# A change to a kernel

A Trainium2 kernel in Tile. Each change is traced through the code before it is run; then its result is given, and at the end why.

## The inputs

From the reference program:

~~~python
D_MODEL = 2048
BATCH = 1
SEQ = 256
DEPTH = 1
CHUNK = 64
CONV_W = 3
D_CONV = D_MODEL
N_HEADS = 16
N_KV_HEADS = 4
HEAD_DIM = 128
GROUP = N_HEADS // N_KV_HEADS
D_ATTN = N_HEADS * HEAD_DIM
D_KV = N_KV_HEADS * HEAD_DIM
IDX_HEADS = 16
IDX_DIM = 64
IDX_W_SCALE = (IDX_HEADS * IDX_DIM) ** -0.5
TOPK_MAX = 256
Q_BLOCK = 128
D_FF = 5632
ALPHA = (2.0 * DEPTH) ** 0.25
BETA = (8.0 * DEPTH) ** -0.25
LN_EPS = 1e-5
N_MOD = 6
_IN_SIZES = (D_CONV, D_CONV, D_CONV,
             D_ATTN, D_KV, D_KV,
             IDX_HEADS * IDX_DIM, IDX_DIM, IDX_HEADS,
             D_MODEL, D_MODEL)
D_IN = sum(_IN_SIZES)
kernel_name = "hybrid_shortconv_dsa_convffn_deepnorm_adaln"
_first_inputs = setup_inputs
_narrow_inputs = setup_inputs
~~~

The reference program's inputs, by name, type and shape:

~~~text
x: float32 [1, 256, 2048]
c: float32 [1, 2048]
w_cond: float32 [1, 2048, 12288]
b_cond: float32 [1, 12288]
w_in: float32 [1, 2048, 14416]
conv_a: float32 [1, 3, 2048]
idx_kn_g: float32 [1, 64]
idx_kn_b: float32 [1, 64]
w_a: float32 [1, 2048, 2048]
w_b: float32 [1, 2048, 2048]
w_o: float32 [1, 2048, 2048]
ln1_g: float32 [1, 2048]
ln1_b: float32 [1, 2048]
w_up: float32 [1, 2048, 11264]
conv_f: float32 [1, 3, 5632]
w_down: float32 [1, 5632, 2048]
ln2_g: float32 [1, 2048]
ln2_b: float32 [1, 2048]
~~~

## The kernel

This version passes the check below. Parts that the changes do not touch are left out, as marked.

~~~python
from contextlib import ExitStack
import numpy as np
import concourse.bass as bass
import concourse.tile as tile
from concourse import mybir
from concourse._compat import with_exitstack
from concourse.masks import make_identity
F32 = mybir.dt.float32
F32R = mybir.dt.float32r
AF = mybir.ActivationFunctionType
ALU = mybir.AluOpType
AX = mybir.AxisListType
P = 128
D = 2048
S = 256
KB = D // P
NT = S // P
G4 = 4
DFF = 5632
NFF = DFF // P
FF1 = 24
HEADS, KVH, HD = 16, 4, 128
IH, IDIM = 16, 64
TOPK = 64
CHUNK = 64
EPS = 1e-5
ALPHA = 2.0 ** 0.25
LOGIT_SCALE = HD ** -0.5
IDX_SCALE = (IH * IDIM) ** -0.5
NEG = -3.0e38
TAKEN = -3.3e38
OFF = -1.0e37
NSEG = 16
SEGS = ((0, 2, 4, 10, 512), (2, 4, 0, 10, 512), (0, 4, 10, 16, 512), (4, 8, 0, 16, 512),
        (8, 16, 0, 8, 256), (8, 12, 8, 16, 512), (12, 16, 8, 16, 512))
AHEAD = 3
LOADS = 4
SMALL_BLOCKS = 6
SMALL = 10
C_B, C_C, C_H, C_Q, C_K, C_V, C_QI, C_KI, C_GA, C_GB = (
    0, 2048, 4096, 6144, 8192, 8704, 9216, 10240, 10320, 12368)
class Step:
    def __init__(self, src, mm, after, width, cond, hold, by_hand):
        self.src, self.mm, self.after, self.width = src, mm, after, width
        self.cond, self.hold, self.by_hand = cond, hold, by_hand
        self.r = self.w = None
class Load:
    def __init__(self, src, width, use, small=False):
        self.src, self.width, self.use, self.small = src, width, use, small
@with_exitstack
def hybrid_block(ctx: ExitStack, tc: tile.TileContext, t, out):
    nc = tc.nc
    PSUM = bass.MemoryType.PSUM
    const = ctx.enter_context(tc.tile_pool(name="const", bufs=1))
    wts = ctx.enter_context(tc.tile_pool(name="wts", bufs=1))
    acts = ctx.enter_context(tc.tile_pool(name="acts", bufs=1))
    tmp = ctx.enter_context(tc.tile_pool(name="tmp", bufs=1))
    psum = ctx.enter_context(tc.tile_pool(name="psum", bufs=1, space=PSUM))
    stream = []
    def step(src, mm=None, after=None, width=D, cond=0.0, hold=None, by_hand=False):
        s = Step(src, mm, after, width, cond, hold, by_hand)
        stream.append(s)
        return s
    def do(f, *a):
        stream.append(lambda: f(*a))
    def mark():
        m = object()
        stream.append(m)
        return m
    def row(ap, n0, n):
        return bass.AP(tensor=ap.tensor, offset=ap.offset + n0, ap=[[0, P], [1, n]])
    def act(name, dt=F32):
        return acts.tile([P, G4, S], dt, tag="act", bufs=25, name=name)
    def rows_tile(name):
        return acts.tile([P, NT, 512], F32, tag="act", bufs=25, name=name)
    def t1k(name):
        return tmp.tile([P, S], F32, tag="t1k", bufs=5, name=name)
    def bank(name):
        return psum.tile([P, 512], F32, tag="mm", bufs=5, name=name)
    def abank(name):
        return psum.tile([P, 512], F32, tag="at", bufs=3, name=name)
    def raw(src, width=D):
        r = wts.tile([P, D], F32, tag="raw", bufs=LOADS, name="raw")
        nc.sync.dma_start(r[:, :width], src)
        return r
    def upper(s, r):
        n = s.width
        hi = wts.tile([P, D], F32R, tag="hi", bufs=4, name="hi")
        nc.scalar.copy(hi[:, :n], r[:, :n])
        s.r, s.w = r, (hi,)
    def lower(s):
        n, r, (hi,) = s.width, s.r, s.w
        lo = wts.tile([P, D], F32R, tag="lo", bufs=4, name="lo")
        nc.vector.tensor_sub(lo[:, :n], r[:, :n], hi[:, :n].bitcast(F32))
        s.w = hi, lo
    def split(hi, lo, x):
        nc.scalar.copy(hi, x)
        nc.vector.tensor_sub(lo, x, hi.bitcast(F32))
    class Split:
        def __init__(self, name):
            self.name, self.tiles = name, []
        def pair(self, b):
            if b // 2 == len(self.tiles):
                self.tiles.append(acts.tile([P, 2, 2, S], F32R, tag="act", bufs=25, name=f"{self.name}{b}"))
            return self.tiles[b // 2]
        def parts(self, b):
            x = self.pair(b)
            return x[:, b % 2, 0, :], x[:, b % 2, 1, :]
        def both(self, b):
            return self.pair(b)[:, b % 2].rearrange("p a b -> p (a b)")
    def wstat(ps, w, x, m=P):
        hi, lo = w
        for k in range(KB):
            wh, wl = hi[:, k * m:(k + 1) * m], lo[:, k * m:(k + 1) * m]
            nc.tensor.matmul(ps, wh, x.both(k), start=k == 0, stop=k == KB - 1, skip_group_check=True)
            nc.tensor.matmul(ps[:, :S], wl, x.parts(k)[0], start=False, stop=k == KB - 1, skip_group_check=True)
    def total(dst, ps):
        nc.scalar.copy(dst, ps[:, S:])
        yield 2
        nc.vector.tensor_add(dst, dst, ps[:, :S])
    def xstat(ps, w, x, b0, n, first=False, last=False):
        s = slice(n * P, (n + 1) * P)
        hi, lo = w
        for i in range(G4):
            xh, xl = x.parts(b0 + i)
            o = slice(i * 512, (i + 1) * 512)
            a, z = first and i == 0, last and i == G4 - 1
            nc.tensor.matmul(ps, xh[:, s], hi[:, o], start=a, stop=False, skip_group_check=True)
            nc.tensor.matmul(ps, xh[:, s], lo[:, o], start=False, stop=False, skip_group_check=True)
            nc.tensor.matmul(ps, xl[:, s], hi[:, o], start=False, stop=z, skip_group_check=True)
    def xstat_halves(pair, w, x, b0, n, first=False, last=False):
        s = slice(n * P, (n + 1) * P)
        hi, lo = w
        for c, ps in enumerate(pair):
# ... lines 135 to 142 left out
            if last:
                yield c
    def row_of(cols, dst, g0=0):
        for g, x in enumerate(dst, g0):
            ps = abank("row")
            for i in range(4):
                k = 4 * g + i
                nc.tensor.transpose(ps[:, i * P:(i + 1) * P], cols[:, k:k + 1].to_broadcast([P, P]), ident)
            nc.scalar.copy(x, ps)
    def flat(x):
        return x.rearrange("p a b -> p (a b)")
    ends_, sides = [], []
    def spawn(work, threads=sides):
        threads.append([work, 1])
    def beside(work, *a):
        do(lambda: spawn(work(*a)))
    def hop(phase):
        for threads in (ends_, sides):
            for th in list(threads):
                if th[1] == phase:
                    try:
                        th[1] = next(th[0])
                    except StopIteration:
                        threads.remove(th)
    def drain():
        while ends_ or sides:
            for phase in (1, 2, 3):
                hop(phase)
    const_mhalf = const.tile([P, 1], F32)
    c_col = const.tile([P, KB], F32)
    ident = const.tile([P, P], F32)
    c_b = tmp.tile([P, D], F32, tag="row", name="c_b")
    bcond = const.tile([P, 6, KB], F32)
    mod = const.tile([P, 6, KB], F32)
    half_sums = const.tile([P, 2, 2], F32)
    conv_a = const.tile([P, KB, 3], F32)
    conv_f = const.tile([P, NFF, 3], F32)
    ln1 = const.tile([P, 2, KB], F32)
    idx_gb = const.tile([P, 2, 2], F32)
    mhalf = const_mhalf
    def dot(p, k):
        def use(r):
            nc.vector.scalar_tensor_tensor(
                r, r, 1.0, c_b, op0=ALU.mult, op1=ALU.mult, accum_out=mod[:, p, k:k + 1])
            if p > 1 and k == KB - 1:
                nc.vector.tensor_add(mod[:, p], mod[:, p], bcond[:, p])
        return Load(t["w_cond"][p * KB + k], D, use)
    later = [(p, k) for p in (2, 3, 4, 5) for k in range(KB)]
    def conditioned(p):
        stream.append(p)
    def later_dot():
        return dot(*later.pop(0))
    u = Split("u")
    xt = {}
    def xload(g, a=0, b=G4):
        if g not in xt:
            xt[g] = act(f"xt{g}")
        nc.sync.dma_start(xt[g][:, a:b], t["x_t"][g][:, a:b])
    def modulate(k):
        g, i = divmod(k, G4)
        hi, lo = u.parts(k)
        shift, scale = mod[:, 0, k:k + 1], mod[:, 1, k:k + 1]
        x = xt[g][:, i, :]
        nc.scalar.activation(hi, x, AF.Identity, scale=scale, bias=shift)
        if k > 0:
            nc.scalar.activation(x, x, AF.Identity, scale=scale, bias=shift)
            nc.gpsimd.tensor_sub(lo, x, hi.bitcast(F32))
    def half_dot(p, k, h):
        def use(r):
            nc.vector.scalar_tensor_tensor(
                r, r, 1.0, c_b[:, h * 1024:(h + 1) * 1024], op0=ALU.mult, op1=ALU.mult,
                accum_out=half_sums[:, p, h:h + 1])
        return Load(t["w_cond"][p * KB + k][:, h * 1024:(h + 1) * 1024], 1024, use, True)
    def half_sum(k):
        nc.vector.tensor_add(half_sums[:, :, 0], half_sums[:, :, 0], bcond[:, :2, k])
        nc.vector.tensor_add(mod[:, :2, k], half_sums[:, :, 0], half_sums[:, :, 1])
    def modulated(k):
        g, i = divmod(k, G4)
        small = k < SMALL_BLOCKS
        items = [half_dot(p, k, h) for p in range(2) for h in range(2)] if small else [dot(0, k), dot(1, k)]
        if i == 2 and g < 3:
            items.insert(0, lambda: xload(g + 1))
        def make():
            yield 2
            modulate(k)
        def end():
            if small:
                half_sum(k)
            else:
                nc.vector.tensor_add(mod[:, :2, k], mod[:, :2, k], bcond[:, :2, k])
            spawn(make())
        return items + [end]
    qi, kT, q = [act(f"qi{g}") for g in range(2)], act("kT"), [act(f"q{g}") for g in range(4)]
    vt = rows_tile("v")
    cc, ch = [[rows_tile(f"{x}{g}") for g in range(4)] for x in ("cc", "ch")]
    dst = qi + [kT, vt] + q + [x for pair in zip(cc, ch) for x in pair]
    assert len(dst) == NSEG
    by_token = [3, *range(8, NSEG)]
    def seg_blocks(ps, w, k, i, n, c, first, last):
        hi, lo = w
        xh, xl = u.parts(k)
        a = slice(i * n + c * P, i * n + (c + 1) * P)
        nc.tensor.matmul(ps, hi[:, a], xh, start=first, stop=False, skip_group_check=True)
        nc.tensor.matmul(ps, hi[:, a], xl, start=False, stop=False, skip_group_check=True)
        nc.tensor.matmul(ps, lo[:, a], xh, start=False, stop=last, skip_group_check=True)
    def seg_tokens(ps, w, k0, k1, n, first=True, last=True):
        hi, lo = w
        for m in range(NT):
            s = slice(m * P, (m + 1) * P)
            for k in range(k0, k1):
                xh, xl = u.parts(k)
                a = slice((k - k0) * n, (k - k0 + 1) * n)
                nc.tensor.matmul(ps[m], xh[:, s], hi[:, a], start=first and k == k0, stop=False)
                nc.tensor.matmul(ps[m], xh[:, s], lo[:, a], start=False, stop=False)
                nc.tensor.matmul(ps[m], xl[:, s], hi[:, a], start=False, stop=last and k == k1 - 1)
    def seg_unit(sg, j, w, ps):
        k0, k1, u0, _, n = SEGS[sg]
        if u0 + j * n // 512 in by_token:
            f = [ps[0], ps[1]] if n == 512 else [ps[0][:, :256], ps[0][:, 256:]]
            seg_tokens(f, w, k0, k1, n)
            return
        for c in range(n // P):
            for k in range(k0, k1):
                seg_blocks(ps[c // 2][:, c % 2 * S:(c % 2 + 1) * S], w, k, k - k0, n, c, k == k0, k == k1 - 1)
    def seg_end(sg, j, ps):
        k0, _, u0, _, n = SEGS[sg]
        x = dst[u0 + j * n // 512]
        for h, p in enumerate(ps):
            if n == 256 and u0 + j * n // 512 in by_token:
                y, p = x[:, :, j % 2 * 256:(j % 2 + 1) * 256], p.rearrange("p (a b) -> p a b", a=2)
            else:
                b = h if n == 512 else j % 2
                y = flat(x)[:, b * 512:(b + 1) * 512]
            if k0 == 0:
                nc.scalar.copy(y, p)
            else:
                nc.vector.tensor_add(y, y, p)
    made = [2]
    def blocks(to):
        items = [x for k in range(made[0], to) for x in modulated(k)]
        made[0] = max(to, made[0])
        return items
    def segment(sg, to, each=None, cond=0.0, late=1):
        k0, k1, u0, u1, n = SEGS[sg]
        num = (u1 - u0) * 512 // n
        items, n0 = blocks(to), 0
        for j in range(num):
            ps = []
            def mm(w, j=j, ps=ps):
                ps += [bank("s") for _ in range(n // 256)]
                seg_unit(sg, j, w, ps)
            def after(j=j, ps=ps):
                seg_end(sg, j, ps)
                return
                yield
            step(t[f"w_s{sg}"][j], mm, after, (k1 - k0) * n, cond)
            n1 = len(items) * (j + 1) // (num - late)
            stream.extend(items[n0:n1])
            n0 = n1
            if each:
                each(j)
    lead_ps = []
    def lead_mm(k, w):
        hi, lo = w
        for j in range(4):
            if k == 0:
                lead_ps.append([(bank if 2 * j + i < 5 else abank)("lead") for i in range(2)])
            ps = lead_ps[j]
            a = slice(j * 512, (j + 1) * 512)
            if j in by_token:
                seg_tokens(ps, (hi[:, a], lo[:, a]), k, k + 1, 512, k == 0, k == 1)
                continue
            for c in range(4):
                seg_blocks(ps[c // 2][:, c % 2 * S:(c % 2 + 1) * S], w, k, j, 512, c,
                           k == 0 and c % 2 == 0, k == 1)
    def lead_split(r, w, j):
        a = slice(j * 512, (j + 1) * 512)
        nc.scalar.copy(w[0][:, a], r[:, a])
        nc.vector.tensor_sub(w[1][:, a], r[:, a], w[0][:, a].bitcast(F32))
    def first():
        nc.sync.dma_start(c_col, t["c"])
        nc.scalar.activation(c_col, c_col, AF.Silu)
        make_identity(nc, ident)
        nc.vector.memset(mhalf, -0.5)
        nc.vector.memset(idx_gb, 0.0)
        cond = [flat(act("cond")) for _ in range(4)]
        for i in range(3):
            nc.sync.dma_start(cond[i], t["w_c0"][i // 2][:, i % 2 * 1024:(i % 2 + 1) * 1024])
        xload(0, 0, 1)
        nc.sync.dma_start(bcond, t["b_cond"])
        for h in range(2):
            nc.sync.dma_start(cond[3][:, h * 512:(h + 1) * 512], t["w_c0"][1][:, 1024 + h * 512:1536 + h * 512])
        r = wts.tile([P, D], F32, tag="raw", bufs=LOADS, name="raw")
        for j in range(4):
            nc.sync.dma_start(r[:, j * 512:(j + 1) * 512], t["w_l"][0][:, j * 512:(j + 1) * 512])
        xload(0, 1, G4)
        ps = abank("cond")
        for i in range(4):
            for k in range(8 * (i % 2), 8 * (i % 2) + 8):
                nc.tensor.matmul(ps[:, i // 2:i // 2 + 1], cond[i][:, k % 8 * P:(k % 8 + 1) * P], c_col[:, k:k + 1],
                                 start=k == 0, stop=k == KB - 1, skip_group_check=True)
            if i < 3:
                for g in ((0,), (1,), (2, 3))[i]:
                    row_of(c_col, [c_b[:, g * 512:(g + 1) * 512]], g)
        w = [[wts.tile([P, D], F32R, tag=x, bufs=4, name=x) for x in ("hi", "lo")] for _ in range(2)]
        nc.vector.tensor_scalar_add(bcond[:, 1:3], bcond[:, 1:3], 1.0)
        nc.vector.tensor_scalar_add(bcond[:, 4:], bcond[:, 4:], 1.0)
        nc.vector.tensor_add(mod[:, :2, 0], ps[:, :2], bcond[:, :2, 0])
        modulate(0)
        x, (xh, xl) = xt[0][:, 0, :], u.parts(0)
        xm = t1k("xm")
        nc.vector.tensor_scalar(xm, x, mod[:, 1, 0:1], mod[:, 0, 0:1], op0=ALU.mult, op1=ALU.add)
        lead_split(r, w[0], 0)
        nc.vector.tensor_sub(xl, xm, xh.bitcast(F32))
        leads.extend([r, w])
    leads = []
    def second():
        r, w = leads[:2]
        for j in range(1, 4):
            lead_split(r, w[0], j)
        lead_mm(0, w[0])
    def third(q):
        w = leads[1]
        modulate(1)
        for j in range(4):
            lead_split(q, w[1], j)
        lead_mm(1, w[1])
    def lead_ends():
        for j in range(4):
            for h in range(2):
                nc.scalar.copy(flat(dst[j])[:, h * 512:(h + 1) * 512], lead_ps[j][h])
    def constants():
        nc.sync.dma_start(conv_a, t["conv_a"])
        nc.sync.dma_start(conv_f, t["conv_f"])
        nc.sync.dma_start(ln1, t["ln1_cols"])
        for j in range(2):
            nc.sync.dma_start(idx_gb[64 * j:64 * j + 64, j, :], t["idx_gb"])
    do(first)
    do(second)
    stream.extend(half_dot(p, 1, h) for p in range(2) for h in range(2))
    do(half_sum, 1)
    stream.append(Load(t["w_l"][1], D, third))
    stream.extend(["split", "split"])
    stream.extend(blocks(3))
    do(lead_ends)
    segment(0, 4, late=2)
    segment(1, 5)
    do(constants)
    segment(2, 8)
    def conv3(dst, x, w):
        for j in (1, 2):
            nc.vector.scalar_tensor_tensor(
                dst[:, j:], x[:, :S - j], w[:, 2 - j:3 - j], dst[:, j:], op0=ALU.mult, op1=ALU.add)
    off = []
    def rstd(dst, var):
        nc.vector.tensor_scalar_add(dst, var, EPS)
        nc.gpsimd.tensor_tensor(dst, dst, mhalf, op=ALU.pow)
    def indexer():
        yield 3
        zz = tmp.tile([P, NT, 2, P], F32, tag="rl", bufs=3, name="zz")
        nc.vector.memset(zz, 0.0)
        kiT = tmp.tile([P, 2, S], F32, tag="kiT", name="kiT")
        wi = tmp.tile([P, NT, IH], F32, tag="wi", name="wi")
        ps = abank("kwT")
        for n in range(NT):
            nc.tensor.transpose(ps[:, n * 256:n * 256 + 80], kw[:80, n * P:(n + 1) * P], ident[:80, :80])
        yield 1
        mvs, rss = [], []
        for n in range(NT):
            pn = ps[:, n * 256:n * 256 + 80]
            nc.scalar.activation(wi[:, n, :], pn[:, 64:80], AF.Copy, scale=IDX_SCALE)
            st = tmp.tile([P, 6], F32, tag="st6", bufs=2, name="st")
            mv = tmp.tile([P, 2], F32, tag="mv", bufs=2, name="mv")
            rs = tmp.tile([P, 1], F32, tag="rs", bufs=2, name="rs")
# ... lines 417 to 442 left out
        for n in range(NT):
            nk = (n + 1) * P
            per = 512 // nk
            sc = tmp.tile([P, S], F32, tag="sc", bufs=2, name="sc")[:, :nk]
            for h0 in range(0, IH, 2 * per):
# ... lines 448 to 457 left out
                for ps in pd:
                    rls.append(tmp.tile([P, 512], F32, tag="rl", bufs=3, name="rl"))
# ... lines 460 to 471 left out
        for n in range(NT):
# ... lines 473 to 476 left out
            m8 = tmp.tile([P, 8], F32, tag="m8", bufs=2, name="m8")
# ... lines 478 to 485 left out
    def attend(g, n):
        nk = (n + 1) * P
        per = 512 // nk
        if n == 0:
            o.append(act(f"o{g}"))
        yield 3
        lg = flat(act("lg"))[:, :4 * nk].rearrange("p (a b) -> p a b", a=4)
        pl = []
        for h0 in range(0, 4, per):
            pl.append(abank("lg"))
            for i in range(per):
                nc.tensor.matmul(
                    pl[-1][:, i * nk:(i + 1) * nk], q[g][:, h0 + i, n * P:(n + 1) * P],
                    kT[:, g, :nk], start=True, stop=True)
        yield 1
        for ps, h0 in zip(pl, range(0, 4, per)):
            nc.vector.scalar_tensor_tensor(
                lg[:, h0:h0 + per, :], ps.rearrange("p (a b) -> p a b", a=per), LOGIT_SCALE,
                off[n][:, None, :].to_broadcast([P, per, nk]), op0=ALU.mult, op1=ALU.add)
        mx = tmp.tile([P, 4], F32, tag="mx", bufs=2, name="mx")
        nc.vector.tensor_reduce(mx, lg, axis=AX.X, op=ALU.max, negate=True)
        yield 2
        sm = tmp.tile([P, 4], F32, tag="sm", bufs=2, name="sm")
        for i in range(4):
            nc.scalar.activation(lg[:, i, :], lg[:, i, :], AF.Exp, bias=mx[:, i:i + 1],
                                 accum_out=sm[:, i:i + 1])
        yield 1
        nc.vector.reciprocal(sm, sm)
        for i in range(4):
            nc.vector.tensor_scalar_mul(lg[:, i, :], lg[:, i, :], sm[:, i:i + 1])
        yield 3
        pt = []
        for k in range(n + 1):
            pt.append(abank("pT"))
            for i in range(4):
                nc.tensor.transpose(pt[-1][:, i * P:(i + 1) * P], lg[:, i, k * P:(k + 1) * P], ident)
        yield 1
        pTs = []
        for ps in pt:
            pTs.append(tmp.tile([P, 512], F32, tag="rl", bufs=3, name="pT"))
            nc.scalar.copy(pTs[-1], ps)
        yield 3
        po = abank("o")
        for k, pT in enumerate(pTs):
            nc.tensor.matmul(po, vt[:, k, g * P:(g + 1) * P], pT, start=k == 0, stop=k == n)
        yield 1
        nc.scalar.copy(o[g][:, :, n * P:(n + 1) * P], po.rearrange("p (a b) -> p a b", a=4))
    def attention():
        while len(off) < NT:
            yield 1
        for g in range(KVH):
            for n in range(NT):
                spawn(attend(g, n))
                for _ in range(3):
                    yield 1
    segment(3, 16)
    kws = []
    def kw_mm(w):
        kws.append(bank("kw"))
        wstat(kws[0][:80], w, u, 80)
    kw = t1k("kw")
    step(t["w_ki"], kw_mm, lambda: total(kw[:80], kws[0][:80]), KB * 80)
    def meanwhile(j):
        if j == 0:
            beside(indexer)
            beside(attention)
        if j == 3:
            do(lambda: ends_.append([qi_there(), 1]))
    def qi_there():
        scored[0] = 1
        return
        yield
    segment(4, 16, meanwhile)
    cv = []
    def convolve(g):
        nc.vector.tensor_mul(flat(cc[g]), flat(cc[g]), flat(ch[g]))
        cv.append(act(f"cv{g}"))
        yield 1
        for h in range(2):
            yield 3
            pt = bank("pz")
            for i in range(2):
                for n in range(NT):
                    c = (2 * h + i) * P
                    nc.tensor.transpose(pt[:, i * S + n * P:i * S + (n + 1) * P], cc[g][:, n, c:c + P], ident)
            yield 1
            for i in range(2):
                nc.scalar.activation(cv[g][:, 2 * h + i, :], pt[:, i * S:(i + 1) * S], AF.Copy,
                                     scale=conv_a[:, 4 * g + 2 * h + i, 2:3])
            yield 2
            for i in range(2):
                conv3(cv[g][:, 2 * h + i, :], pt[:, i * S:(i + 1) * S], conv_a[:, 4 * g + 2 * h + i, :])
            yield 1
    for j in range(8, NSEG):
        ps = []
        for sg in (5, 6):
            k0, k1, u0, _, n = SEGS[sg]
            def mm(w, sg=sg, k0=k0, k1=k1, n=n, ps=ps):
                if sg == 5:
                    ps += [bank("s"), bank("s")]
                seg_tokens(ps, w, k0, k1, n, sg == 5, sg == 6)
            def after(j=j, ps=ps):
                for n in range(NT):
                    nc.vector.tensor_add(dst[j][:, n, :], dst[j][:, n, :], ps[n])
                if j % 2:
                    spawn(convolve((j - 8) // 2))
                return
                yield
            step(t[f"w_s{sg}"][j - u0], mm, after if sg == 6 else None)
    ya = Split("ya")
    for j in range(KB):
        ps = []
        def mm(w, ps=ps):
            ps.append(bank("cb"))
            wstat(ps[0], w, u)
        def after(j=j, ps=ps):
            y, b = cv[j // 4][:, j % 4, :], t1k("b")
            yield from total(b, ps[0])
            nc.vector.tensor_mul(y, y, b)
            yield 1
            hi, lo = ya.parts(j)
            nc.scalar.copy(hi, y)
            yield 2
            nc.vector.tensor_sub(lo, y, hi.bitcast(F32))
        step(t["w_in"][j], mm, after, cond=0.1)
    def columns(name, w, c, x, each):
        ps = []
        for g in range(4):
            def mm(w, g=g):
                if g == 0:
                    ps.extend([bank(name), bank(name)])
                for n in range(NT):
                    xstat(ps[n], w, x, g * G4, n, g == 0, g == 3)
            def after():
                for n in range(NT):
                    each(n, ps[n])
                return
                yield
            step(t[w][c * 4 + g], mm, after if g == 3 else None, cond=0.75)
    def gated(c, x, gate, w, m):
        sg = []
        def gate_row(n, ps):
            if n == 0:
                sg.append(rows_tile("sg"))
                m.append(rows_tile("ma"))
            nc.scalar.activation(sg[0][:, n, :], ps, AF.Sigmoid)
        columns("g", "w_g", gate * 4 + c, u, gate_row)
        def product(n, ps):
            nc.vector.tensor_mul(m[-1][:, n, :], ps, sg[0][:, n, :])
            if n == NT - 1 and gate:
                spawn(merged(c))
# ... lines 637 to 639 left out
    def split_o():
        for k in range(KB):
            split(*yb.parts(k), o[k // 4][:, k % 4, :])
            if k % 4 == 3:
                yield 2
# ... lines 645 to 670 left out
    ab = const.tile([P, 2, KB], F32)
    st = tmp.tile([P, NT, 8, 6], F32, tag="stats", bufs=1, name="st1")
    u2 = Split("u2")
    def gate_rows():
        gm.extend(flat(x)[:, h * 512:(h + 1) * 512] for x in (act("gm"), act("gm")) for h in range(2))
        row_of(mod[:, 2, :], gm)
    def residual(c):
        v.append(rows_tile(f"v{c}"))
        xrs.append(rows_tile(f"xr{c}"))
        nc.sync.dma_start(xrs[c], t["x"][:, :, c * 512:(c + 1) * 512])
    def gated_rows(c, n, p, a0=0, a1=512):
        a = slice(a0, a1)
        y = v[c][:, n, a]
        nc.vector.tensor_mul(y, gm[c][:, a], p[:, :a1 - a0])
        nc.vector.scalar_tensor_tensor(y, xrs[c][:, n, a], ALPHA, y, op0=ALU.mult, op1=ALU.add)
        for i in range(a0, a1, 256):
            nc.vector.bn_stats(st[:, n, (c * 512 + i) // 256, :], v[c][:, n, i:i + 256])
    def moments(st, n):
        mv = tmp.tile([P, 2], F32, tag="mv", bufs=2, name="mv")
        rs = tmp.tile([P, 1], F32, tag="rs", bufs=2, name="rs")
        nc.vector.bn_aggr(mv, st[:, n].rearrange("p a b -> p (a b)"))
        rstd(rs, mv[:, 1:2])
        return mv[:, 0:1], rs
    def offset(mean, rs):
        off = tmp.tile([P, 1], F32, tag="nmr", bufs=2, name="nmr")
        nc.vector.scalar_tensor_tensor(off, mean, -1.0, rs, op0=ALU.mult, op1=ALU.mult)
        return off
    def rows_after(f, c, pm, *a):
        for n in range(NT):
            f(c, n, pm[n], *a)
            yield 2
    do(gate_rows)
    for c in range(4):
        do(residual, c)
        pm = []
        for g in range(4 if c < 3 else 1):
            def mm(w, c=c, g=g, pm=pm):
                if g == 0:
                    pm += [bank("m0"), bank("m1")] + [bank("m2")] * (c == 3)
                xstat(pm[0], w, mg, g * G4, 0, g == 0, g == 3)
                if c < 3:
                    xstat(pm[1], w, mg, g * G4, 1, g == 0, g == 3)
                else:
                    list(xstat_halves(pm[1:], w, mg, g * G4, 1, g == 0))
# ... lines 715 to 717 left out
    def gains():
        nc.vector.tensor_mul(ab[:, 0, :], ln1[:, 0, :], mod[:, 4, :])
        nc.vector.tensor_mul(ab[:, 1, :], ln1[:, 1, :], mod[:, 4, :])
        nc.vector.tensor_add(ab[:, 1, :], ab[:, 1, :], mod[:, 3, :])
# ... lines 722 to 724 left out
    def normed(n, rs, off, on_act):
        for g in range(KB // G4):
            y = v[g][:, n, :]
            if g in on_act:
                nc.scalar.activation(y, y, AF.Identity, scale=rs, bias=off)
            else:
                nc.vector.tensor_scalar(y, y, rs, off, op0=ALU.mult, op1=ALU.add)
    def turned_rows(n, g, ps):
        for i in range(G4):
            nc.tensor.transpose(ps[:, i * P:(i + 1) * P], v[g][:, n, i * P:(i + 1) * P], ident)
    def modulated2(n, g, ps):
        x = tmp.tile([P, G4, P], F32, tag="rl", bufs=3, name="u2")
# ... lines 737 to 746 left out
    def parts2(n, g, x, h, eng):
        lower2(n, g, x, h, upper2(n, g, x, h), eng)
    def upper2(n, g, x, h):
        w = u2.pair(g * G4 + 2 * h)
        hi = w[:, :, 0, n * P:(n + 1) * P]
        nc.scalar.copy(hi, x[:, 2 * h:2 * h + 2, :])
        return hi
    def lower2(n, g, x, h, hi, eng):
        lo = u2.pair(g * G4 + 2 * h)[:, :, 1, n * P:(n + 1) * P]
        eng.tensor_sub(lo, x[:, 2 * h:2 * h + 2, :], hi.bitcast(F32))
    firsts = [Step(t["w_up"][f], None, None, D, 0.0, None, True) for f in (0, NFF, 1)]
    fp = []
    def up_hi(j, k, n):
        hi = firsts[j].w[0]
        y = fp[j].rearrange("p (a b) -> p a b", a=2)[:, :, n * P:(n + 1) * P]
        nc.tensor.matmul(y, hi[:, k * P:(k + 1) * P], u2.pair(k)[:, k % 2, :, n * P:(n + 1) * P],
                         start=k == 0 and n == 0, stop=False, skip_group_check=True)
    def up_lo(j, k):
        lo = firsts[j].w[1]
        nc.tensor.matmul(fp[j][:, :S], lo[:, k * P:(k + 1) * P], u2.parts(k)[0], start=False, stop=k == KB - 1,
                         skip_group_check=True)
    saved = {}
    def first_norm():
        ws = [s.w for s in ends]
        for i, w in enumerate(ws):
            xstat(po[0], w, mg, (i + 1) * G4, 0, False, i == 2)
        gated_rows(3, 0, po[0])
        mean, rs = moments(st, 0)
        off0 = offset(mean, rs)
        normed(0, rs, off0, ())
        for i in (0, 1):
            list(xstat_halves(po[1:], ws[i], mg, (i + 1) * G4, 1))
# ... lines 779 to 794 left out
        last = hi
# ... lines 796 to 835 left out
        stream.append(Load(s_.src, D, lambda r, s_=s_: upper(s_, r)))
# ... lines 837 to 840 left out
    def ln_load(c):
        gr = lnr[c] = rows_tile("lnrow")
        nc.sync.dma_start(gr[:, 0, :], row(t["ln1_g"], c * 512, 512))
        nc.sync.dma_start(gr[:, 1, :], row(t["ln1_b"], c * 512, 512))
    def ln_apply(c):
        gr = lnr[c]
        for n in range(NT):
            nc.gpsimd.tensor_mul(v[c][:, n, :], v[c][:, n, :], gr[:, 0, :])
            nc.gpsimd.tensor_add(v[c][:, n, :], v[c][:, n, :], gr[:, 1, :])
    st2 = tmp.tile([P, NT, 8, 6], F32, tag="stats2", bufs=1, name="st2")
    gf, ln2 = [], []
    def output(n):
        mean, rs = moments(st2, n)
        for c in range(4):
            y = v[c][:, n, :]
            nc.vector.scalar_tensor_tensor(y, y, mean, ln2[c][:, 0, :], op0=ALU.subtract, op1=ALU.mult)
        for c in range(4):
            y = v[c][:, n, :]
            nc.vector.scalar_tensor_tensor(y, y, rs, ln2[c][:, 1, :], op0=ALU.mult, op1=ALU.add)
            nc.sync.dma_start(out[n * P:(n + 1) * P, c * 512:(c + 1) * 512], y)
    def channel(h, f, f0, hold):
        pa, pg, y = [], [], []
        def mm_a(w):
            pa.append(bank("ha"))
            wstat(pa[0], w, u2)
# ... lines 866 to 875 left out
        def mm_g(w):
            pg.append(bank("hg"))
            wstat(pg[0], w, u2)
# ... lines 879 to 900 left out
    def down_rows(c, n, p, half, a0=0, a1=512):
        a = slice(a0, a1)
        x = v[c][:, n, a]
        y = tmp.tile([P, 512], F32, tag="rl", bufs=3, name="yd")[:, :a1 - a0]
# ... lines 905 to 911 left out
    def second_gate():
        row_ = tmp.tile([P, D], F32, tag="row", name="gf")
        gf.extend(row_[:, g * 512:(g + 1) * 512] for g in range(4))
        row_of(mod[:, 5, :], gf)
    def ln2_load(c):
        ln2.append(rows_tile("ln2"))
        nc.sync.dma_start(ln2[c][:, 0, :], row(t["ln2_g"], c * 512, 512))
        nc.sync.dma_start(ln2[c][:, 1, :], row(t["ln2_b"], c * 512, 512))
    for half, (f0, f1) in enumerate(((0, FF1), (FF1, NFF))):
# ... lines 921 to 934 left out
        for c in range(4):
            pm = []
            final = half == 1 and c == 3
            for g in range(ng - 3 if final else ng):
                def mm(w, g=g, pm=pm, h=h, ng=ng, final=final):
                    if g == 0:
                        pm += [bank("y0"), bank("y1")] + [bank("y2")] * final
                    xstat(pm[0], w, h, g * G4, 0, g == 0, g == ng - 1)
                    if final:
                        list(xstat_halves(pm[1:], w, h, g * G4, 1, g == 0))
                    else:
                        xstat(pm[1], w, h, g * G4, 1, g == 0, g == ng - 1)
                step(t["w_down"][c * (NFF // G4) + f0 // G4 + g], mm,
                     (lambda c=c, pm=pm, half=half: rows_after(down_rows, c, pm, half)) if g == ng - 1 else None)
            if final:
                last = [step(t["w_down"][c * (NFF // G4) + f0 // G4 + g]) for g in range(ng - 3, ng)]
                def finish(pm=pm, h=h, ng=ng):
                    for i, s in enumerate(last):
                        xstat(pm[0], s.w, h, (ng - 3 + i) * G4, 0, False, i == 2)
                    down_rows(3, 0, pm[0], 1)
                    output(0)
                    for i, s in enumerate(last):
                        for c in xstat_halves(pm[1:], s.w, h, (ng - 3 + i) * G4, 1, False, i == 2):
                            down_rows(3, 1, pm[1 + c], 1, c * 256, c * 256 + 256)
                    output(1)
                do(finish)
    steps = [s for s in stream if isinstance(s, Step)]
    order, passed, at, credit = [], set(), 0, 0.0
    split_to = {upper: 0, lower: 0}
    def split_next(part, to):
        while split_to[part] < min(to, len(steps)):
            x = steps[split_to[part]]
            if x.hold and x.hold not in passed:
                return
            if not x.by_hand:
                order.append(Load(x.src, x.width, lambda r, x=x: upper(x, r), x.width <= 1024) if part is upper
                             else lambda x=x: lower(x))
            split_to[part] += 1
    for s in stream:
        if isinstance(s, int):
            while later and later[0][0] <= s:
                order.append(later_dot())
        elif s == "split":
            split_next(upper, split_to[upper] + 1)
            split_next(lower, split_to[upper])
        elif not isinstance(s, Step):
            if isinstance(s, Load) or callable(s):
                order.append(s)
            else:
                passed.add(s)
        else:
            at += 1
            order.append(lambda: hop(1))
            split_next(upper, at + AHEAD)
            split_next(lower, min(at + AHEAD - 1, split_to[upper]))
            if later:
                credit += s.cond
                if credit >= 1.0:
                    credit -= 1.0
                    order.append(later_dot())
            if s.mm:
                order.append(lambda s=s: s.mm(s.w))
            order.append(lambda: hop(2))
            order.append(lambda: hop(3))
            if s.after:
                order.append(lambda s=s: spawn(s.after(), ends_))
    loads = [x for x in order if isinstance(x, Load)]
    begun, used, held = [], 0, {False: 0, True: 0}
    def small(src, width):
        r = flat(act("raw"))
        nc.sync.dma_start(r[:, :width], src)
        return r
    with tc.manual_schedule():
        for x in order:
            if not isinstance(x, Load):
                x()
                continue
            while len(begun) < len(loads):
                y = loads[len(begun)]
                if held[y.small] >= (SMALL if y.small else LOADS - 1 + (used > 0)):
                    break
                held[y.small] += 1
                begun.append(small(y.src, y.width) if y.small else raw(y.src, y.width))
            held[x.small] -= 1
            used += 1
            x.use(begun[used - 1])
def _columns(w):
    k, n = w.shape
    return np.ascontiguousarray(w.reshape(k // P, P, n // P, P).transpose(2, 1, 0, 3)).reshape(n // P, P, k)
def _rows(w):
    k, n = w.shape
    w = w.reshape(k // 512, 4, P, n // 512, 512).transpose(3, 0, 2, 1, 4)
    return np.ascontiguousarray(w).reshape(n // 512 * (k // 512), P, 2048)
def _segment(w, k0, k1, u0, u1, n):
    w = w[k0 * P:k1 * P, u0 * 512:u1 * 512].reshape(k1 - k0, P, -1, n).transpose(2, 1, 0, 3)
    return np.ascontiguousarray(w).reshape(w.shape[0], P, (k1 - k0) * n)
def _layout(a):
    x, w_in = a["x"][0], a["w_in"][0]
    both = np.stack([w_in[:, C_C:C_H].reshape(D, 4, 512), w_in[:, C_H:C_Q].reshape(D, 4, 512)], 2)
    seg = np.concatenate([w_in[:, a:b] for a, b in (
        (C_QI, C_KI), (C_K, C_V), (C_V, C_QI), (C_Q, C_K))] + [both.reshape(D, 2 * D)], 1)
    return {
        "x": x.reshape(NT, P, D).transpose(1, 0, 2),
        "x_t": x.T.reshape(KB // G4, G4, P, S).transpose(0, 2, 1, 3),
        "c": a["c"].reshape(KB, P).T,
        "w_cond": a["w_cond"][0].T.reshape(6 * KB, P, D),
        "b_cond": a["b_cond"][0].reshape(6, KB, P).transpose(2, 0, 1),
        "w_c0": np.stack([a["w_cond"][0][:, p * D:p * D + P].reshape(KB, P, P).transpose(1, 0, 2).reshape(P, D)
                          for p in range(2)]),
        "w_l": seg[:2 * P, :D].reshape(2, P, D),
        "w_in": _columns(w_in[:, :C_C]),
        "w_g": _rows(w_in[:, C_GA:]),
        "w_ki": w_in[:, C_KI:C_KI + 80].reshape(KB, P, 80).transpose(1, 0, 2).reshape(P, KB * 80),
        **{f"w_s{i}": _segment(seg, *g) for i, g in enumerate(SEGS)},
        "conv_a": a["conv_a"][0].reshape(3, KB, P).transpose(2, 1, 0),
        "idx_gb": np.stack([a["idx_kn_g"][0], a["idx_kn_b"][0]], 1),
        "w_a": _rows(a["w_a"][0]),
        "w_b": _rows(a["w_b"][0]),
        "w_o": _rows(a["w_o"][0]),
        "ln1_cols": np.stack([a["ln1_g"][0], a["ln1_b"][0]]).reshape(2, KB, P).transpose(2, 0, 1),
        "ln1_g": a["ln1_g"][0],
        "ln1_b": a["ln1_b"][0],
        "w_up": _columns(a["w_up"][0]),
        "conv_f": a["conv_f"][0].reshape(3, NFF, P).transpose(2, 1, 0),
        "w_down": _rows(a["w_down"][0]),
        "ln2_g": a["ln2_g"][0],
        "ln2_b": a["ln2_b"][0],
    }
def build(shapes):
    import concourse.bacc as bacc
    nc = bacc.Bacc("TRN2", target_bir_lowering=False, num_devices=1, dynamic_dma_scratch_size=512)
    t = {n: nc.dram_tensor(f"in_{n}", list(s), F32, kind="ExternalInput").ap() for n, s in shapes.items()}
    out = nc.dram_tensor("out", [S, D], F32, kind="ExternalOutput").ap()
    with tile.TileContext(nc, schedule_with_timeline_sim=True) as tc:
        hybrid_block(tc, t, out)
    return nc
def kernel(**inputs):
    from concourse.bass_utils import run_bass_kernel_spmd
    arrays = {n: np.ascontiguousarray(v) for n, v in _layout({k: np.asarray(v) for k, v in inputs.items()}).items()}
    nc = build({n: v.shape for n, v in arrays.items()})
    r = run_bass_kernel_spmd(nc, [{f"in_{n}": v for n, v in arrays.items()}], core_ids=[0])
    return r.results[0]["out"].reshape(1, S, D)
~~~

## The check

Each version is built for the chip and then run in the instruction-level simulator with its race detector on. The run must end, and the outputs must be finite and agree with the reference within bounds. A version can fail by a data race, a semaphore race, a deadlock, NaN or inf, wrong values, a read of memory that it has not written, or a refusal by the build. The simulator fills memory that was never written with NaN and refuses most reads of bytes that still belong to an earlier tile. Tile gives a tile its slot at its first write; tiles of one tag take their slots in the order in which the code first writes them, while other ready work may be reordered; a deadlock over slots is found when the kernel is built.

## Change 1, to the kernel above

~~~diff
--- before.py
+++ after.py
@@ -31,11 +31,13 @@
 TAKEN = -3.3e38
 OFF = -1.0e37
 NSEG = 16
-SEGS = ((0, 2, 4, 10, 512), (2, 4, 0, 10, 512), (0, 4, 10, 16, 512), (4, 8, 0, 16, 512),
-        (8, 16, 0, 8, 256), (8, 12, 8, 16, 512), (12, 16, 8, 16, 512))
+SEGS = ((0, 2, 4, 10, 512), (0, 4, 10, 16, 512), (2, 4, 0, 10, 512), (4, 8, 0, 10, 512),
+        (4, 8, 10, 16, 512), (8, 12, 10, 16, 512), (8, 16, 0, 8, 256), (8, 12, 8, 10, 512),
+        (12, 16, 8, 16, 512))
 AHEAD = 3
 LOADS = 4
 SMALL_BLOCKS = 6
+WARM = (14, 12, 16)
 SMALL = 10
 C_B, C_C, C_H, C_Q, C_K, C_V, C_QI, C_KI, C_GA, C_GB = (
     0, 2048, 4096, 6144, 8192, 8704, 9216, 10240, 10320, 12368)
@@ -44,6 +46,7 @@
         self.src, self.mm, self.after, self.width = src, mm, after, width
         self.cond, self.hold, self.by_hand = cond, hold, by_hand
         self.r = self.w = None
+        self.small = False
 class Load:
     def __init__(self, src, width, use, small=False):
         self.src, self.width, self.use, self.small = src, width, use, small
@@ -175,6 +178,7 @@
     bcond = const.tile([P, 6, KB], F32)
     mod = const.tile([P, 6, KB], F32)
     half_sums = const.tile([P, 2, 2], F32)
+    lead_sums = const.tile([P, 8], F32)
     conv_a = const.tile([P, KB, 3], F32)
     conv_f = const.tile([P, NFF, 3], F32)
     ln1 = const.tile([P, 2, KB], F32)
@@ -255,25 +259,25 @@
                 nc.tensor.matmul(ps[m], xh[:, s], hi[:, a], start=first and k == k0, stop=False)
                 nc.tensor.matmul(ps[m], xh[:, s], lo[:, a], start=False, stop=False)
                 nc.tensor.matmul(ps[m], xl[:, s], hi[:, a], start=False, stop=last and k == k1 - 1)
-    def seg_unit(sg, j, w, ps):
-        k0, k1, u0, _, n = SEGS[sg]
-        if u0 + j * n // 512 in by_token:
+    def seg_unit(sg, u, half, w, ps, first, last):
+        k0, k1, _, _, n = SEGS[sg]
+        if u in by_token:
             f = [ps[0], ps[1]] if n == 512 else [ps[0][:, :256], ps[0][:, 256:]]
-            seg_tokens(f, w, k0, k1, n)
+            seg_tokens(f, w, k0, k1, n, first, last)
             return
         for c in range(n // P):
             for k in range(k0, k1):
-                seg_blocks(ps[c // 2][:, c % 2 * S:(c % 2 + 1) * S], w, k, k - k0, n, c, k == k0, k == k1 - 1)
-    def seg_end(sg, j, ps):
-        k0, _, u0, _, n = SEGS[sg]
-        x = dst[u0 + j * n // 512]
+                seg_blocks(ps[c // 2][:, c % 2 * S:(c % 2 + 1) * S], w, k, k - k0, n, c,
+                           first and k == k0 and c % 2 == 0, last and k == k1 - 1)
+    def seg_end(u, half, ps, keep):
+        x = dst[u]
         for h, p in enumerate(ps):
-            if n == 256 and u0 + j * n // 512 in by_token:
-                y, p = x[:, :, j % 2 * 256:(j % 2 + 1) * 256], p.rearrange("p (a b) -> p a b", a=2)
+            if half is not None and u in by_token:
+                y, p = x[:, :, half * 256:(half + 1) * 256], p.rearrange("p (a b) -> p a b", a=2)
             else:
-                b = h if n == 512 else j % 2
+                b = h if half is None else half
                 y = flat(x)[:, b * 512:(b + 1) * 512]
-            if k0 == 0:
+            if keep:
                 nc.scalar.copy(y, p)
             else:
                 nc.vector.tensor_add(y, y, p)
@@ -282,25 +286,33 @@
         items = [x for k in range(made[0], to) for x in modulated(k)]
         made[0] = max(to, made[0])
         return items
-    def segment(sg, to, each=None, cond=0.0, late=1):
-        k0, k1, u0, u1, n = SEGS[sg]
-        num = (u1 - u0) * 512 // n
-        items, n0 = blocks(to), 0
-        for j in range(num):
+    def segments(sgs, u0, u1, to=0, late=1, each=None, then=None):
+        n = SEGS[sgs[0]][4]
+        units = [(u, h) for u in range(u0, u1) for h in ((None,) if n == 512 else (0, 1))]
+        items, n0, at = blocks(to), 0, 0
+        for i, (u, half) in enumerate(units):
             ps = []
-            def mm(w, j=j, ps=ps):
-                ps += [bank("s") for _ in range(n // 256)]
-                seg_unit(sg, j, w, ps)
-            def after(j=j, ps=ps):
-                seg_end(sg, j, ps)
-                return
-                yield
-            step(t[f"w_s{sg}"][j], mm, after, (k1 - k0) * n, cond)
-            n1 = len(items) * (j + 1) // (num - late)
-            stream.extend(items[n0:n1])
-            n0 = n1
+            for sg in sgs:
+                k0, k1, ua, _, _ = SEGS[sg]
+                def mm(w, sg=sg, u=u, half=half, ps=ps):
+                    if sg == sgs[0]:
+                        ps += [bank("s") for _ in range(n // 256)]
+                    seg_unit(sg, u, half, w, ps, sg == sgs[0], sg == sgs[-1])
+                def after(u=u, half=half, ps=ps):
+                    seg_end(u, half, ps, SEGS[sgs[0]][0] == 0)
+                    if then:
+                        then(u)
+                    return
+                    yield
+                j = u - ua if half is None else 2 * (u - ua) + half
+                x = step(t[f"w_s{sg}"][j], mm, after if sg == sgs[-1] else None, (k1 - k0) * n)
+                x.small = sg == 0
+                at += 1
+                n1 = len(items) * at // (len(units) * len(sgs) - late)
+                stream.extend(items[n0:n1])
+                n0 = n1
             if each:
-                each(j)
+                each(i)
     lead_ps = []
     def lead_mm(k, w):
         hi, lo = w
@@ -325,39 +337,50 @@
         make_identity(nc, ident)
         nc.vector.memset(mhalf, -0.5)
         nc.vector.memset(idx_gb, 0.0)
-        cond = [flat(act("cond")) for _ in range(4)]
-        for i in range(3):
-            nc.sync.dma_start(cond[i], t["w_c0"][i // 2][:, i % 2 * 1024:(i % 2 + 1) * 1024])
+        cond = [[flat(act("cond")) for _ in range(2)] for _ in range(2)]
+        pieces = [(0, 0, 0, 1024), (1, 0, 0, 1024), (0, 1, 0, 1024), (1, 1, 0, 512), (1, 1, 512, 1024)]
+        for p, h, a, b in pieces:
+            nc.sync.dma_start(cond[p][h][:, a:b], t["w_cond"][p * KB][:, h * 1024 + a:h * 1024 + b])
+        r = wts.tile([P, D], F32, tag="raw", bufs=LOADS, name="raw")
+        nc.sync.dma_start(r[:, :512], t["w_l"][0][:, :512])
         xload(0, 0, 1)
         nc.sync.dma_start(bcond, t["b_cond"])
-        for h in range(2):
-            nc.sync.dma_start(cond[3][:, h * 512:(h + 1) * 512], t["w_c0"][1][:, 1024 + h * 512:1536 + h * 512])
-        r = wts.tile([P, D], F32, tag="raw", bufs=LOADS, name="raw")
-        for j in range(4):
+        for j in range(1, 4):
             nc.sync.dma_start(r[:, j * 512:(j + 1) * 512], t["w_l"][0][:, j * 512:(j + 1) * 512])
         xload(0, 1, G4)
-        ps = abank("cond")
-        for i in range(4):
-            for k in range(8 * (i % 2), 8 * (i % 2) + 8):
-                nc.tensor.matmul(ps[:, i // 2:i // 2 + 1], cond[i][:, k % 8 * P:(k % 8 + 1) * P], c_col[:, k:k + 1],
-                                 start=k == 0, stop=k == KB - 1, skip_group_check=True)
-            if i < 3:
-                for g in ((0,), (1,), (2, 3))[i]:
-                    row_of(c_col, [c_b[:, g * 512:(g + 1) * 512]], g)
+        warm = bank("warm")
+        for g in range(4):
+            ps = (bank if g == 3 else abank)("row")
+            for i in range(4):
+                nc.tensor.transpose(ps[:, i * P:(i + 1) * P],
+                                    c_col[:, 4 * g + i:4 * g + i + 1].to_broadcast([P, P]), ident)
+            (nc.vector.tensor_copy if g % 2 else nc.scalar.copy)(c_b[:, g * 512:(g + 1) * 512], ps)
+        for i, x in enumerate((None, cond[0][1], cond[1][1])):
+            for _ in range(WARM[i]):
+                nc.tensor.transpose(warm[:, :P], ident if x is None else x[:, -P:], ident)
+        for i, (p, h, a, b) in enumerate(pieces):
+            x = cond[p][h][:, a:b]
+            nc.vector.scalar_tensor_tensor(
+                x, x, 1.0, c_b[:, h * 1024 + a:h * 1024 + b], op0=ALU.mult, op1=ALU.mult,
+                accum_out=lead_sums[:, i:i + 1])
         w = [[wts.tile([P, D], F32R, tag=x, bufs=4, name=x) for x in ("hi", "lo")] for _ in range(2)]
-        nc.vector.tensor_scalar_add(bcond[:, 1:3], bcond[:, 1:3], 1.0)
-        nc.vector.tensor_scalar_add(bcond[:, 4:], bcond[:, 4:], 1.0)
-        nc.vector.tensor_add(mod[:, :2, 0], ps[:, :2], bcond[:, :2, 0])
+        nc.vector.tensor_add(mod[:, :2, 0], lead_sums[:, :2], lead_sums[:, 2:4])
+        nc.vector.tensor_add(mod[:, 1:2, 0], mod[:, 1:2, 0], lead_sums[:, 4:5])
+        nc.vector.tensor_add(mod[:, :2, 0], mod[:, :2, 0], bcond[:, :2, 0])
+        nc.vector.tensor_scalar_add(mod[:, 1:2, 0], mod[:, 1:2, 0], 1.0)
+        nc.scalar.copy(w[0][0][:, :512], r[:, :512])
         modulate(0)
         x, (xh, xl) = xt[0][:, 0, :], u.parts(0)
         xm = t1k("xm")
         nc.vector.tensor_scalar(xm, x, mod[:, 1, 0:1], mod[:, 0, 0:1], op0=ALU.mult, op1=ALU.add)
-        lead_split(r, w[0], 0)
+        nc.vector.tensor_sub(w[0][1][:, :512], r[:, :512], w[0][0][:, :512].bitcast(F32))
         nc.vector.tensor_sub(xl, xm, xh.bitcast(F32))
         leads.extend([r, w])
     leads = []
     def second():
         r, w = leads[:2]
+        nc.vector.tensor_scalar_add(bcond[:, 1:3], bcond[:, 1:3], 1.0)
+        nc.vector.tensor_scalar_add(bcond[:, 4:], bcond[:, 4:], 1.0)
         for j in range(1, 4):
             lead_split(r, w[0], j)
         lead_mm(0, w[0])
@@ -385,10 +408,10 @@
     stream.extend(["split", "split"])
     stream.extend(blocks(3))
     do(lead_ends)
-    segment(0, 4, late=2)
-    segment(1, 5)
+    segments((0,), 4, 10, 4, 2)
     do(constants)
-    segment(2, 8)
+    segments((1,), 10, 16, 8)
+    segments((2, 3), 0, 10, 12)
     def conv3(dst, x, w):
         for j in (1, 2):
             nc.vector.scalar_tensor_tensor(
@@ -536,9 +559,9 @@
         for g in range(KVH):
             for n in range(NT):
                 spawn(attend(g, n))
-                for _ in range(3):
+                for _ in range(2 + n):
                     yield 1
-    segment(3, 16)
+    segments((4, 5), 10, 16, 16, 3)
     kws = []
     def kw_mm(w):
         kws.append(bank("kw"))
@@ -555,7 +578,7 @@
         scored[0] = 1
         return
         yield
-    segment(4, 16, meanwhile)
+    segments((6,), 0, 8, each=meanwhile)
     cv = []
     def convolve(g):
         nc.vector.tensor_mul(flat(cc[g]), flat(cc[g]), flat(ch[g]))
@@ -576,22 +599,11 @@
             for i in range(2):
                 conv3(cv[g][:, 2 * h + i, :], pt[:, i * S:(i + 1) * S], conv_a[:, 4 * g + 2 * h + i, :])
             yield 1
-    for j in range(8, NSEG):
-        ps = []
-        for sg in (5, 6):
-            k0, k1, u0, _, n = SEGS[sg]
-            def mm(w, sg=sg, k0=k0, k1=k1, n=n, ps=ps):
-                if sg == 5:
-                    ps += [bank("s"), bank("s")]
-                seg_tokens(ps, w, k0, k1, n, sg == 5, sg == 6)
-            def after(j=j, ps=ps):
-                for n in range(NT):
-                    nc.vector.tensor_add(dst[j][:, n, :], dst[j][:, n, :], ps[n])
-                if j % 2:
-                    spawn(convolve((j - 8) // 2))
-                return
-                yield
-            step(t[f"w_s{sg}"][j - u0], mm, after if sg == 6 else None)
+    def pair_done(u):
+        if u % 2:
+            spawn(convolve((u - 8) // 2))
+    segments((7, 8), 8, 10, then=pair_done)
+    segments((8,), 10, 16, then=pair_done)
     ya = Split("ya")
     for j in range(KB):
         ps = []
@@ -967,7 +979,7 @@
             if x.hold and x.hold not in passed:
                 return
             if not x.by_hand:
-                order.append(Load(x.src, x.width, lambda r, x=x: upper(x, r), x.width <= 1024) if part is upper
+                order.append(Load(x.src, x.width, lambda r, x=x: upper(x, r), x.small) if part is upper
                              else lambda x=x: lower(x))
             split_to[part] += 1
     for s in stream:
@@ -999,7 +1011,7 @@
             if s.after:
                 order.append(lambda s=s: spawn(s.after(), ends_))
     loads = [x for x in order if isinstance(x, Load)]
-    begun, used, held = [], 0, {False: 0, True: 0}
+    begun, used, held = {}, 0, {False: 0, True: 0}
     def small(src, width):
         r = flat(act("raw"))
         nc.sync.dma_start(r[:, :width], src)
@@ -1009,15 +1021,14 @@
             if not isinstance(x, Load):
                 x()
                 continue
-            while len(begun) < len(loads):
-                y = loads[len(begun)]
-                if held[y.small] >= (SMALL if y.small else LOADS - 1 + (used > 0)):
-                    break
-                held[y.small] += 1
-                begun.append(small(y.src, y.width) if y.small else raw(y.src, y.width))
+            for i in range(used, min(used + 12, len(loads))):
+                y = loads[i]
+                if i not in begun and held[y.small] < (SMALL if y.small else LOADS - 1 + (used > 0)):
+                    held[y.small] += 1
+                    begun[i] = small(y.src, y.width) if y.small else raw(y.src, y.width)
             held[x.small] -= 1
             used += 1
-            x.use(begun[used - 1])
+            x.use(begun.pop(used - 1))
 def _columns(w):
     k, n = w.shape
     return np.ascontiguousarray(w.reshape(k // P, P, n // P, P).transpose(2, 1, 0, 3)).reshape(n // P, P, k)
@@ -1039,8 +1050,6 @@
         "c": a["c"].reshape(KB, P).T,
         "w_cond": a["w_cond"][0].T.reshape(6 * KB, P, D),
         "b_cond": a["b_cond"][0].reshape(6, KB, P).transpose(2, 0, 1),
-        "w_c0": np.stack([a["w_cond"][0][:, p * D:p * D + P].reshape(KB, P, P).transpose(1, 0, 2).reshape(P, D)
-                          for p in range(2)]),
         "w_l": seg[:2 * P, :D].reshape(2, P, D),
         "w_in": _columns(w_in[:, :C_C]),
         "w_g": _rows(w_in[:, C_GA:]),
~~~

### Trace

1. Hunks in order.
 - `SEGS`: nine ranges, re-cut over k and unit; new `WARM`.
 - `Step.small`: new flag.
 - `lead_sums`: new const tile, 32 bytes per partition.
 - `seg_unit`, `seg_end`: take unit, half, first, last, keep. PSUM tag "mm", targets `dst[u]`.
 - `segments`: chains several weight slices into one PSUM group.
 - `first`: block 0 modulation by vector dots instead of matmuls; `warm` bank; the `bcond` +1 moves to `second`.
 - Calls: new order of segments and blocks.
 - `attention`: spacing 2+n instead of 3.
 - Convolution steps: replaced by `pair_done` and two `segments` calls.
 - Load loop: 12-entry window, dict `begun`; `x.small` replaces the width test.
 - `_layout`: `w_c0` removed.

2. Does every unit receive k 0..16 once? Units 0-3: lead 0-2, sg2 2-4, sg3 4-8, sg6 8-16. Units 4-7: sg0, sg2, sg3, sg6. Units 8, 9: sg0, sg2, sg3, sg7 8-12, sg8 12-16. Units 10-15: sg1 0-4, sg4 4-8, sg5 8-12, sg8. Complete, with no overlap. The weight index `j = u - ua if half is None else 2 * (u - ua) + half` gives sg8 unit 10 index 2 and sg6 unit 7 half 1 index 15 of 16.

3. Who writes `dst[u]` first? `keep` is `SEGS[sgs[0]][0] == 0`, true for (0,) and (1,), so units 4-15 are copied; `lead_ends` copies 0-3. All others add afterwards. For n=256, unit 3 uses `x[:, :, half * 256:...]`, as by_token needs; the rest use half `b = half`.

4. Do the names collide? `seg_unit` has an integer parameter `u`, but `u.parts` is called inside `seg_blocks` and `seg_tokens`, which close over the outer Split. `mm` and `after` bind sg, u, half and ps by default arguments.

5. PSUM flags. In one bank, c=0 starts with `first and k == k0 and c % 2 == 0`, clearing the bank's bits; c=1 then writes with start False. The Trainium skill's PSUM page says a matmul without the first flag overwrites where the bit is clear, so c=1 overwrites, then accumulates. In the (2,3) chain the second slice has first False and only adds. `seg_tokens` in a chain uses one bank per m with 512 columns, so each start clears only its own bank. With n=256 the two m share a bank, but m=0 has finished all k before m=1 starts, and its data is not cleared.

6. Are blocks modulated before use? `end` spawns `make`; the next step's hop(1) reaches yield 2 and hop(2) modulates, after that step's mm. sg0 is steps 1-6; block 3 has 5 items over divisor 4, all in after step 4, modulated in step 5. sg1 (k<4) begins at step 7. Blocks 4-7: 17 items over divisor 5 give 3, 6, 10, 13, 17, in after step 11, modulated in step 12; sg3 first runs at step 14. Blocks 8-11: divisor 19, last items after step 31, modulated in step 32; sg5 begins at step 34. Blocks 12-15: divisor 12-3=9, in after step 41, modulated in step 42; the key step is 45. With to=0 `blocks` is empty and no divisor is zero (15, 3, 5).

7. Block 0 arithmetic. The pieces give lead_sums 0=(p0,h0), 1=(p1,h0), 2=(p0,h1), 3 and 4=(p1,h1 parts). The adds give p0=0+2 and p1=1+3+4, plus bcond, plus 1 for the scale. `w_cond[p*KB]` rows are the outputs and `c_b` is c in natural order, as in `half_dot`. bcond's +1 in `second` comes before `half_sum(1)`, the next reader. All four `c_b` quarters are written before the dots.

8. Warm transposes read `ident`, cond[0][1] columns 896-1023 (loaded by piece 2) and cond[1][1] the same columns (piece 4). Both are written, fp32 and in SBUF. The later in-place dots are a write after read that Tile orders. Nobody reads `warm`. Is the bank released? Its last accessor precedes `lead_mm`, which takes five "mm" and three "at" banks; the "row" tiles are also evacuated by then. `x[:, -P:]` relies on NumPy-like slicing with a negative start, which the printed lines do not otherwise exercise.

9. `r` pieces: columns :512 arrive before `nc.scalar.copy(w[0][0][:, :512], r[:, :512])`; the other three are split in `second`. `xt[0]` block 0 is loaded before `modulate(0)`.

10. Load window. Could the load at index `used` be missing? Each kind is begun in index order, and a full count of one kind contains its earliest unused member, so `begun.pop(used - 1)` finds its key. At used=0 the window 0..11 begins ten smalls and raw index 4; index 11 waits. Raw count stays at most 4; an extra wait is only for a `lower` whose input is already loaded. Out-of-order begins do not change the order of the loads within a kind.

11. Act slots, 25. Start: 4 cond, xt0, up to 10 small, u0: 16. Around step 6: 10 dst or fewer, 2 u, xt1, about 8 small: 21. In sg1: at most 16 dst, 4 u, xt1, xt2 and a dwindling set of smalls; at step 9 there are 12 dst, 3 u, xt1 and 3 small: 19. In (2,3): 16+6+xt2+xt3=24. Block 14: 16+8+xt3=25, exactly full and not over. sg2 loads now use raw, which relieves act.

12. Later act use. The indexer frees two qi before attention. Then 8 u, kT, vt, four q or o, 8 cc/ch/cv, one lg: 23. `ch` dies at the multiply before `cv` is first written, and q[g] is last read two hops before o[g] is first written. In the ya phase at j=15: 8+8+2+4+1+1=24.

13. Attention spacing. With (g,0) spawned at A and (g,1) at A+2, "at" banks at A+3 hop 3 are 1 (pT) plus 2 (lg): 3 of 3. At A+6 hop 3: one po plus one lg. pT tiles: one at A+4, two at A+6, of 3 "rl". Needs for q[g]: ready at unit-step 10+2g, read at X+5g+1; g=0 is strictest and unchanged. Following convolution is shorter by 6 steps while attention is shorter by 4, so the margin before `split_o` shrinks by about 2 steps. The length of `indexer` is partly left out; the ya phase alone gives 16 steps.

14. Convolution banks. Pairs now finish every 2 steps. Two "pz" can be live beside two "s", or two "cb": 4 of 5. `pair_done` maps 9→0, 11→1, 15→3, and both tiles of each pair are finished in order.

15. act 102400, raw/hi/lo 98304, row 8192, t1k 5120, rl 6144, kiT 2048, sc 2048, wi 128, stats 768, small tmp about 448, const about 2432: 228032 before, 228064 after adding 32, under 229376-512=228864. Tiles in left-out lines prevent a final total, but growth is 32 bytes.

16. Weighing. No certain fault was found. The riskiest new access is the chained PSUM group with start only at c%2==0, closed by `first and k == k0 and c % 2 == 0` clearing the whole bank. Remaining risks are the exactly full act tag, the two-step thinner attention margin and the 32 extra bytes. The version is expected to pass.

Verdict before the run: it passes the check (chance of passing: 77 in 100).

### Result

The version passed the check. It also gave the right result on a Trainium2 chip.

## Why change 1 passed

A near version deadlocked:

~~~text
DeadlockException: Deadlock detected!
Tile u8_1137 (needed by I-1138, InstActivation from kernel.py::209) is waiting for a slot of tag 'act' of pool 'acts' (bufs=25); all of that tag's slots are held by cc0_90, cc1_91, cc2_92, cc3_93, ch0_94, ch1_95, ch2_96, ch3_97, kT_84, q0_85, q1_86, q2_87, q3_88, qi0_82, qi1_83, raw_1083, raw_827, raw_952, raw_991, u0_211, u2_438, u4_723, u6_859, v_89, xt2_771.
Tile raw_1164 (needed by I-1165, InstDMACopy from kernel.py::86) is waiting for a slot of tag 'raw' (without tag= or offset=, a tile's tag is its name) of pool 'wts' (bufs=4); all of that tag's slots are held by raw_1081, raw_1144, raw_989, raw_994.
[cut]
~~~

From that version to this one:

~~~diff
--- before.py
+++ after.py
@@ -47,4 +47,5 @@
         self.cond, self.hold, self.by_hand = cond, hold, by_hand
         self.r = self.w = None
+        self.small = False
 class Load:
     def __init__(self, src, width, use, small=False):
@@ -305,5 +306,6 @@
                     yield
                 j = u - ua if half is None else 2 * (u - ua) + half
-                step(t[f"w_s{sg}"][j], mm, after if sg == sgs[-1] else None, (k1 - k0) * n)
+                x = step(t[f"w_s{sg}"][j], mm, after if sg == sgs[-1] else None, (k1 - k0) * n)
+                x.small = sg == 0
                 at += 1
                 n1 = len(items) * at // (len(units) * len(sgs) - late)
@@ -558,5 +560,5 @@
             for n in range(NT):
                 spawn(attend(g, n))
-                for _ in range(3):
+                for _ in range(2 + n):
                     yield 1
     segments((4, 5), 10, 16, 16, 3)
@@ -978,5 +980,5 @@
                 return
             if not x.by_hand:
-                order.append(Load(x.src, x.width, lambda r, x=x: upper(x, r), x.width <= 1024) if part is upper
+                order.append(Load(x.src, x.width, lambda r, x=x: upper(x, r), x.small) if part is upper
                              else lambda x=x: lower(x))
             split_to[part] += 1
~~~

The place most likely to break was tag 'act' (bufs=25). In the near version, `x.width <= 1024` sends the load of every two-block 512-wide slice through `small`, which takes an 'act' slot. After the re-cut that means sg0 and also `(2, 4, 0, 10, 512)`, which now runs when all 16 `dst` tiles are live.

The message lists 16 destinations (8 cc/ch, kT, v, 4 q, 2 qi), u0, u2, u4, u6, xt2 and four 'act' tiles named raw: 16+4+1+4=25. u8, needed by I-1138, has no slot. The four are likely loads of the (2, 4) slices: their `upper` and `lower` come later in the code, and the activation that waits for u8 likely stands ahead of those `upper` copies on the Scalar queue.

The passing version sets `x.small = sg == 0` and passes `x.small` to the Load. The (2, 4) slices then use 'raw', and the count with u8 is 16+5+1=22. Later peaks are 24, then 25 at block 14, which still fits.

The old kernel also had the width test. There the (2, 4) segment ran before units 10 to 15 were written, so at most ten `dst` tiles were live. The deciding rule, the bounded slots of a tag, comes from the message; the order comes from the code. The attention spacing plays no part, since the stall comes before attention.

The trace in hindsight. The forecast was right. Step 11 decided it: it counts 'act' through u8 to block 14 and says "sg2 loads now use raw, which relieves act", the very difference from the near version. Step 16 names the chained PSUM group as the riskiest access and lists the full act tag second. One count is off without changing the verdict: step 12 says q[g] is last read two hops before o[g] is first written, but by step 13's spacing the read is at A+3 hop 3 and the write at A+5 hop 1, four hops later; the order it relies on holds. The result settles the negative slice `x[:, -P:]` of step 8, the full 25 slots of step 11, the thinner attention margin of step 13 and the 32 extra bytes of step 15. Steps 13 and 15 rested partly on left-out lines (`indexer`, unseen temporaries).

To carry over. When segments are reordered and a width test picks the pool of a prefetched load, list which loads now match the test and add them to the tiles of that tag live at their new place. Do this up to the next first write that a full tag would block.
